# A change to a kernel

A Trainium2 kernel in raw Bass. Each change is traced through the code before it is run; then its result is given, and at the end why.

## The inputs

From the reference program:

~~~python
D_MODEL = 1024
BATCH = 1
SEQ = 512
DEPTH = 2
CTX_LEN = 256
GRID_W = 64
N_EVEN = (DEPTH + 1) // 2
N_ODD = DEPTH // 2
EPS = 1e-6
D_FOURIER = D_MODEL // 2
N_FOURIER_GROUPS = 4
FOURIER_GROUP_DIM = D_FOURIER // N_FOURIER_GROUPS
D_HYENA = D_MODEL // 2
HYENA_EMB_DIM = 33
HYENA_BANDS = (HYENA_EMB_DIM - 1) // 2
HYENA_FILTER_WIDTH = 64
HYENA_TARGET = 1e-2
HYENA_FAST_DECAY_PCT = 0.3
HYENA_SLOW_DECAY_PCT = 1.5
HYENA_MIN_DECAY = math.log(HYENA_TARGET) / HYENA_FAST_DECAY_PCT
HYENA_MAX_DECAY = math.log(HYENA_TARGET) / HYENA_SLOW_DECAY_PCT
MLA_HEADS = 16
Q_LORA_RANK = 256
KV_LORA_RANK = 128
QK_NOPE_DIM = 64
QK_ROPE_DIM = 32
V_HEAD_DIM = 64
QK_HEAD_DIM = QK_NOPE_DIM + QK_ROPE_DIM
ROPE_THETA = 10000.0
Q_BLOCK = 128
D_FF = 2816
N_MEM = 256
DA_HEADS = 4
DA_HEAD_DIM = 64
DA_V_DIM = 2 * DA_HEAD_DIM
DA_WIDTH = DA_HEADS * DA_V_DIM
HG_HEADS = 4
HG_DK = 128
HG_DV = 128
HG_WIDTH = HG_HEADS * HG_DV
HG_CHUNK = 64
HG_MIN_FORGET = 1e-20
MX_HEADS = 4
CONV_W = 3
def setup_inputs(seed=0):
    out = dict(first_inputs(seed))
    for name, value in second_inputs(seed + 1).items():
        if name != "x":
            out[name + "_2"] = value
    return out
def setup_inputs(seed=0):
    import zlib
    import numpy as np
    out = dict(_drawn_inputs(seed))
    spreads = {}
    factors = {'ctx': 3.252,
     'norm1': 7.996,
     'norm2': 33.733,
     'b_mod': 3.244,
     'ffn_conv_b': 64.0,
     'hy_conv_b': 8.0,
     'hy_filt_b1': 8.0,
     'hy_filt_b2': 8.0,
     'hy_filt_b3': 8.0,
     'hy_freq': 8.0,
     'mla_q_a_norm': 63.108,
     'mla_kv_a_norm': 64.0,
     'mla_q_norm': 58.258,
     'mla_k_norm': 64.0,
     'da_lambda_2': 3.129,
     'da_norm_g_2': 33.149,
     'hg_lb_fwd_2': 8.0,
     'hg_lb_bwd_2': 8.0,
     'hg_norm_g_2': 29.293,
     'conv_b_2': 6.651,
     'mem_2': 4.727,
     'w_mem_kv_2': 4.661}
    for name, (base, spread) in spreads.items():
        noise = np.random.default_rng([zlib.crc32(name.encode()), seed]).standard_normal(out[name].shape)
        drawn = base * np.exp(spread * noise) if base else spread * noise
        out[name] = __import__('jax').numpy.asarray(drawn.astype(out[name].dtype))
    for name, factor in factors.items():
        out[name] = (out[name] * factor).astype(out[name].dtype)
    return out
~~~

## The kernel

This version passes the check below. Parts that the changes do not touch are left out, as marked.

~~~python
import math
from contextlib import ExitStack
from functools import partial
from itertools import chain, count
import numpy as np
import concourse.bass as bass
from concourse import mybir
ALU = mybir.AluOpType
ACT = mybir.ActivationFunctionType
AX = mybir.AxisListType.X
F32 = mybir.dt.float32
F32R = mybir.dt.float32r
# ... lines 13 to 15 left out
S = 512
# ... lines 17 to 51 left out
    def at(self, *key):
        if not Steps.counted:
            return self.sem, self.value.get(key, 0)
        return self.sem, self.value[key]
# ... lines 56 to 68 left out
class Banks:
# ... lines 70 to 75 left out
    def claim(self, pool, n):
        self.pools[pool] = [x for x in self.turn if x not in self.kept][:n]
        self.kept.update(self.pools[pool])
    def take_in(self, pool, *key):
        b = self.pools[pool].pop(0)
        self.pools[pool].append(b)
        self.former[key], self.holder[b], self.place[key] = self.holder[b], key, b
        return b
    def release(self, pool):
        for b in self.pools.pop(pool):
            self.kept.discard(b)
            self.turn.remove(b)
            self.turn.append(b)
    def take(self, *key):
        b = next(x for x in self.turn if x not in self.kept)
        self.turn.remove(b)
        self.turn.append(b)
        self.former[key], self.holder[b] = self.holder[b], key
        self.place[key] = b
        return b
    def hold(self, *key):
        b = next((x for x in self.kept if self.holder[x][0] == key[0]), None)
        if b is None:
# ... lines 99 to 107 left out
    def free(self, *key):
        before = self.former[key]
        if before is None:
            return None, 0
        return self.empty[before] if Steps.counted else (None, 0)
class Nothing:
    def __getattr__(self, name):
        return self
    def __call__(self, *args, **kw):
        return self
# ... lines 118 to 120 left out
    def wait_ge(self, sem, value):
        if value > self.met.get(id(sem), 0):
            self.met[id(sem)] = value
            self.e.wait_ge(sem, value)
# ... lines 125 to 144 left out
class Ring:
    def __init__(self, tile, sems):
        self.tile, self.sems, self.splits = tile, sems, []
        self.order, self.place, self.freed, self.beside = [], {}, {}, {}
# ... lines 149 to 161 left out
    def next(self):
        self.p += 1
        self.ask(self.p + SPLITS)
        return self.p - 1
    def here(self, name):
        at = self.beside.setdefault(self.n, [])
# ... lines 168 to 180 left out
class Group:
    def __init__(self, key, units):
        self.key, self.units = key, units
        self.last, self.kt = units[-1][0], units[-1][2]
class Linear:
    def __init__(self, ring, name):
        self.ring, self.name, self.groups = ring, name, []
    def group(self, key, srcs):
        units = []
        for src, n, k0, k1 in srcs:
            units.append((len(self.ring.splits), k0, k1))
            self.ring.splits.append((src, n))
        self.groups.append(Group(key, units))
# ... lines 194 to 200 left out
    def crossed(self, src, n, kt, per):
        units = [[] for _ in range(n)]
        for a in range(0, kt, per):
            for x in range(n):
                units[x].append((len(self.ring.splits), a, a + per))
                self.ring.splits.append((src[x][:, a * 128:(a + per) * 128], per * 128))
        self.groups += [Group(x, u) for x, u in enumerate(units)]
        return self
def last_of(gen):
    for _ in gen:
        pass
def program(nc, dr, out):
    ctx = ExitStack()
    with ctx:
# ... lines 215 to 227 left out
        sm = sb("sm", [128, 448])
# ... lines 229 to 231 left out
        T = sb("T", [128, NT, 512])
# ... lines 233 to 236 left out
        AR = nc.alloc_sbuf_tensor_at("AR", [128, ARENA], F32, offset=base)
# ... lines 238 to 241 left out
        bank = Banks()
        ring = Ring(ringt, [sem(f"ring{i}_landed") for i in range(SLOTS)])
        works = {}
        for w_ in ("split", "mod", "norm", "lin", "filt", "four", "hyena", "ffn", "mla", "att", "turn", "da", "mem",
# ... lines 246 to 248 left out
        hy, fw, mla, att, trn, da, mem, hg, st0 = (works[x] for x in ("hyena", "ffn", "mla", "att", "turn", "da", "mem",
# ... lines 250 to 257 left out
        def buf(off, *dims):
            n = 1
            for d in dims:
                n *= d
            assert off + n <= ARENA, (off, n)
            a = AR[:, off:off + n]
            if len(dims) == 2:
                a = a.rearrange("p (a b) -> p a b", a=dims[0])
            elif len(dims) == 3:
                a = a.rearrange("p (a b c) -> p a b c", a=dims[0], b=dims[1])
            return a
        def hx(k):
# ... lines 270 to 272 left out
        halves = (hx, hc)
# ... lines 274 to 296 left out
        L_tok, L_mq, L_hg, L_hv, L_mix, L_ffb = [], [], [], [], [], []
        for l_ in range(2):
# ... lines 299 to 302 left out
            L_mq.append(Linear(ring, f"mq{l_}").rows(dr["w_in_feat"][l_], 12, 16, 8))
            L_hg.append(Linear(ring, f"hg{l_}").rows(dr["w_in_feat"][l_], 0, 12, 8))
# ... lines 305 to 310 left out
        def cast_to(act, upto):
            while ring.cast <= min(upto, len(ring.splits) - 1):
                p = ring.cast
                ring.cast += 1
                n = ring.splits[p][1]
                r = ring.place.get(p, 0)
                act.wait_ge(*ring.landed(r))
                if p >= SPLITS:
                    act.wait_ge(*split.pe.at("used", p - SPLITS))
                act.copy(WH[:, p % SPLITS, 0:n], ring.ap(r)).then_inc(*split.a.up("high", p))
# ... lines 321 to 329 left out
        def pair_pe(pe, L, ins, pair):
            opened = []
            for g in pair:
                streams = ins(g)
                (p, k0, k1), = g.units
                assert ring.next() == p and (k0, k1) == (0, g.kt)
                opened.append((g, streams, [bank.take(L.name, g.key, i) for i in range(len(streams))], p))
            for k in range(pair[0].kt):
                c = slice(k * 128, k * 128 + 128)
                for g, streams, bs, p in opened:
# ... lines 340 to 342 left out
                    for i, (get, N, ready) in enumerate(streams):
# ... lines 344 to 347 left out
                        for done in ready(k):
                            pe.wait_ge(*done)
# ... lines 350 to 354 left out
        def unit_pe(pe, L, g, unit, streams, bs, order=None):
            p, k0, k1 = unit
            order = range(k0, k1) if order is None else order
            assert ring.next() == p
            pe.wait_ge(*split.g.at("low", p))
            for k in order:
                c = slice((k - k0) * 128, (k - k0) * 128 + 128)
                high, low = WH[:, p % SPLITS, c], WL[:, p % SPLITS, c]
                first, last = k0 == 0 and k == order[0], k1 == g.kt and k == order[-1]
                for i, (get, N, ready) in enumerate(streams):
                    o = PS[bs[i]][:, 0:N]
                    xh, xl = get(k)
                    if first:
                        pe.wait_ge(*bank.free(L.name, g.key, i))
                    for done in ready(k):
                        pe.wait_ge(*done)
                    pe.matmul(o, high, xh, first, False)
                    pe.matmul(o, high, xl, False, False)
                for i, (get, N, ready) in enumerate(streams):
                    m = pe.matmul(PS[bs[i]][:, 0:N], low, get(k)[0], False, last)
            m.then_inc(*split.pe.up("used", p))
        def linear_pe(pe, L, ins, beside=None, groups=None, front=0):
            groups = L.groups if groups is None else groups
            if front:
                pair_pe(pe, L, ins, groups[:front])
                for _ in range(front):
                    if beside is not None:
                        next(beside, None)
            for g in groups[front:]:
                streams = ins(g)
                bs = [bank.take(L.name, g.key, i) for i in range(len(streams))]
                for unit in g.units:
                    unit_pe(pe, L, g, unit, streams, bs)
                if beside is not None:
                    next(beside, None)
        def token_tiles_pe(pe, L, g, ready):
            bs = [bank.take(L.name, g.key, t) for t in range(4)]
            bank.kept.update(bs)
            for p, k0, k1 in g.units:
                assert ring.next() == p
                pe.wait_ge(*split.g.at("low", p))
                for k in range(k0, k1):
                    c = slice((k - k0) * 512, (k - k0) * 512 + 512)
                    high, low = WH[:, p % SPLITS, c], WL[:, p % SPLITS, c]
                    for done in ready(k):
                        pe.wait_ge(*done)
                    xh, xl = hx(k)
# ... lines 402 to 413 left out
        def token_pe(pe, L, g, ready):
            last_of(token_tiles_pe(pe, L, g, ready))
# ... lines 416 to 450 left out
        def adaln_pe(pe, chunks):
# ... lines 452 to 458 left out
            for c in chunks:
                rows_pe(pe, c)
                if before is not None:
# ... lines 462 to 469 left out
        def adaln_v(dve, chunks):
            before = None
            for c in chunks:
                if before is not None:
# ... lines 474 to 486 left out
        def some_a(act, c0, n, waits=()):
            for done in waits:
                act.wait_ge(*done)
# ... lines 490 to 493 left out
        def scales_v(dve, i, name, part):
            dve.wait_ge(*mod.v.now())
            for s in range(2):
                d = sm[:, 80 + 8 * s:88 + 8 * s]
# ... lines 498 to 500 left out
        def first_sums_a(act, name, src, N, r):
            for k in range(8):
                if k >= 4:
                    act.wait_ge(*nm.v.at("first", name, k - 4 if k > 4 else 1))
                act.activation(T[:, 2 + k % 4 if k else r, 0:N], src(k), ACT.Square).then_inc(*nm.a.up("square", name, k))
        def first_sums_v(dve, name, N, r):
            dve.wait_ge(*nm.a.at("square", name, 0))
            for k in range(1, 8):
                dve.wait_ge(*nm.a.at("square", name, k))
                dve.wait_ge(*nm.v.now())
                dve.tensor_tensor(T[:, r, 0:N], T[:, r, 0:N], T[:, 2 + k % 4, 0:N], ALU.add).then_inc(
                    *nm.v.up("first", name, k))
        def first_sums_pe(pe, name, N, r):
            b = bank.take("sum", name)
            pe.wait_ge(*bank.free("sum", name))
            pe.wait_ge(*nm.v.at("first", name, 7))
# ... lines 517 to 529 left out
        def gather_g(pool, name, k, acc, src, N, done):
            pool.wait_ge(*done)
# ... lines 532 to 536 left out
        def quarters_pe(pe, b, at, src, N, first, last):
            w = N // 4
            for g in range(4):
                m = pe.matmul(PS[b][32 * g:32 * g + 32, at:at + w], ones[:, 0:32], src[:, g * w:g * w + w], first, last)
            return m
        def whole_pe(pe, name, N, at, shared=None):
# ... lines 543 to 563 left out
        def mod_streams(name, i, part, gains):
            res = []
            for s in range(2):
                res.append(Stream(name + "xc"[s], lambda k, s=s: xs[s][:, k, :], (S, SC)[s],
                                  lambda k, s=s: sm[:, 80 + 8 * s + k:81 + 8 * s + k],
# ... lines 569 to 577 left out
        def parts_v(dve, name, sts, inplace=False):
# ... lines 579 to 588 left out
            for q in sts:
                dve.wait_ge(*(nm.pe.at("whole", q.name) if q.r is None else nm.v.at("inverse", q.name)))
            dve.wait_ge(*nm.v.now())
            for j, (k, s) in enumerate(items):
# ... lines 593 to 597 left out
                root = ps("whole", q.name)[:, 0:q.N] if q.r is None else T[:, q.r, 0:q.N]
                up = nm.v.up("scaled", name, j) if k < 7 or q.r is not None else bank.emptied(("whole", q.name), nm.v, "scaled",
# ... lines 600 to 646 left out
        def ln_sums_a(act, q, n, done):
            if n == 0:
                act.activation(spare[:, :], ones[:, 0:1], ACT.Sqrt).then_inc(*nm.a.up())
            act.wait_ge(*done)
# ... lines 651 to 653 left out
        def ln_sums_g(pool, q, n, done):
            if n < 7:
                gather_g(pool, q.name, n, 6, X[:, n, :], S, done)
                gather_g(pool, q.name + "2", n, 7, T[:, 4 + n % 2, :], S, nm.a.at("square", q.name, n))
        OFF = 2
        def ln_pe(pe, q, done):
            name = q.name
            mean, first, second = (bank.take(x, name) for x in ("mean", "first", "sum"))
            for x in ("mean", "first", "sum"):
# ... lines 663 to 665 left out
            quarters_pe(pe, first, 0, T[:, 6, :], S, True, False)
            pe.wait_ge(*nm.g.at("add", name + "2", 6))
            quarters_pe(pe, second, 0, T[:, 7, :], S, True, False)
            pe.wait_ge(*done)
            quarters_pe(pe, first, 0, X[:, 7, :], S, False, True).then_inc(*nm.pe.up("first total", name))
# ... lines 671 to 690 left out
        def mean_a(act, q):
            act.wait_ge(*nm.pe.at("first total", q.name))
            act.activation(T[:, 2, 0:128], ps("first", q.name)[:, 0:128], ACT.Square, scale=1.0 / D).then_inc(
                *bank.emptied(("first", q.name), nm.a, "square of mean", q.name))
# ... lines 695 to 779 left out
        def filter_v(dve):
# ... lines 781 to 792 left out
            dve.tensor_copy(sm[:, 76:80], sm[:, 64:68].bitcast(I32)).then_inc(*filt.v.up())
            ang = sm[:, 160:192].rearrange("p (a b) -> p a b", a=4)
            dve.wait_ge(*filt.v.now())
            dve.tensor_tensor(ang, sm[:, 76:80].unsqueeze(2).to_broadcast([128, 4, 8]),
                              sm[:, 68:76].unsqueeze(1).to_broadcast([128, 4, 8]), ALU.mult).then_inc(*filt.v.up())
            sine_v(dve, ("cos",), sm[:, 96:128], sm[:, 160:192], sm[:, 192:224], 1)
            sine_v(dve, ("sin",), sm[:, 128:160], sm[:, 160:192], sm[:, 192:224], 0)
        def filter_a(act):
# ... lines 801 to 806 left out
            for x, at in (("cos", 96), ("sin", 128)):
                act.wait_ge(*filt.v.at("angle", x))
                act.activation(sm[:, at:at + 32], sm[:, at:at + 32], ACT.Sin).then_inc(*filt.a.up("sine", x))
        def in_dst(n, s):
            return fbuf((O_U, O_X0, O_X1, O_VV)[n // 4], n % 4, s)
        def in_pe(pe, beside):
            sts = mod_streams("n0", 0, 0, "norm1")
            linear_pe(pe, L_in, lambda g: [(halves[s], (S, SC)[s], parts_done("n0", sts, s)) for s in range(2)], beside,
                      front=2)
            next(beside, None)
        def in_a(act, beside):
            for g in L_in.groups:
                n = g.key
                cast_to(act, g.last + 2)
                next(beside, None)
# ... lines 822 to 829 left out
            cast_to(act, L_in.groups[-1].last + 3)
            next(beside, None)
        def in_v(dve, beside):
            for g in L_in.groups:
                n = g.key
                next(beside, None)
# ... lines 836 to 844 left out
            next(beside, None)
# ... lines 846 to 858 left out
        rn = sm[:, 192:200].rearrange("p (s c) -> p s c", s=2)
# ... lines 860 to 863 left out
        def turn_u_pe(pe, s):
            L, LT = LEN[s]
            pe.wait_ge(*lin.v.at("in end"))
# ... lines 867 to 872 left out
        def tables_pe(pe):
# ... lines 874 to 879 left out
            pe.wait_ge(*lin.a.at("in end"))
# ... lines 881 to 1000 left out
        def sizes_v(dve):
            dve.wait_ge(*hy.pe.at("sizes"))
            dve.reciprocal(sm[:, 192:200], ps("sizes")[:, 0:8]).then_inc(*bank.emptied(("sizes",), hy.v, "rn"))
# ... lines 1004 to 1061 left out
        def product(eng, steps, i, half, p, u, v, beside=iter(())):
# ... lines 1063 to 1067 left out
            next(beside, None)
# ... lines 1069 to 1134 left out
        def mixer_pe(pe, side):
# ... lines 1136 to 1157 left out
            last_of(side)
        def mixer_v(dve, side):
# ... lines 1160 to 1183 left out
            last_of(side)
        def mixer_a(act, side):
# ... lines 1186 to 1209 left out
            last_of(side)
# ... lines 1211 to 1217 left out
        def high_a(act, s, ks):
            for k in ks:
                act.wait_ge(*four.v.at("y", 4 * s + k) if k < 4 else hy.v.at("out", s, k - 4))
                for done in out_free(k, s):
                    act.wait_ge(*done)
# ... lines 1223 to 1229 left out
        def out_pe(pe):
            linear_pe(pe, L_out, lambda g: [(halves[s], (S, SC)[s], out_ready(s)) for s in range(2)], front=2)
            norm_pe(pe, ["n1x", "n1c"], 10)
        def out_a(act):
# ... lines 1234 to 1236 left out
            for g in L_out.groups:
                cast_to(act, g.last + 2)
                residual_a(act, L_out, g, g.key, ["n1x", "n1c"])
            cast_to(act, g.last + 3)
# ... lines 1241 to 1273 left out
        def ffn_pe(pe, L, ready, beside=None):
            def ins(g):
                if g.key[0] == "up":
                    return [(halves[s], (S, SC)[s], ready(s)) for s in range(L.nst)]
# ... lines 1278 to 1280 left out
            linear_pe(pe, L, ins, beside, front=2)
        def ffn_a(act, L, cw, cb, val_conv, down_a, end=lambda: None, beside=iter(())):
            slots = 8 if L.nst == 2 else 12
            for x, g in enumerate(L.groups):
                if x:
                    next(beside, None)
                cast_to(act, g.last + 2)
# ... lines 1288 to 1302 left out
                for s in range(L.nst):
# ... lines 1304 to 1307 left out
                    else:
                        if n >= slots:
                            x = max(x for x in range(len(L.sizes)) if L.bounds[x] <= n - slots)
# ... lines 1311 to 1313 left out
            end()
            cast_to(act, g.last + 3)
        def ffn_v(dve, L, cw, val_conv, down_v, beside=iter(())):
            for x, g in enumerate(L.groups):
                if x:
                    next(beside, None)
# ... lines 1320 to 1347 left out
        def ffn_g(pool, L, down_g, end=lambda: None):
# ... lines 1349 to 1352 left out
            end()
# ... lines 1354 to 1361 left out
        def ffn1_a(act, L, sums):
# ... lines 1363 to 1365 left out
            ffn_a(act, L, lambda j, n: col("ffn_conv_w", 66 * L.i + 22 * j + n),
                  lambda n: col("ffn_conv_b", 22 * L.i + n), False, down, beside=spread(adaln_a(act, BESIDE[L.i])))
# ... lines 1368 to 1372 left out
        def last_ffn_a(act, L, q, cw, cb, val_conv, beside=iter(())):
# ... lines 1374 to 1376 left out
            ffn_a(act, L, cw, cb, val_conv, down, lambda: mean_a(act, q), beside)
# ... lines 1378 to 1388 left out
        tabs = sm[:, 320:448].rearrange("p (a b) -> p a b", a=4)
# ... lines 1390 to 1396 left out
        rq, nrq = (sm[:, x:x + 32].rearrange("p (g i) -> p g i", g=2) for x in (0, 32))
        st = sm[:, 224:256]
        st2, meanq = sm[:, 160:184], sm[:, 256:272]
        fk, scratch24 = sm[:, 272:296], sm[:, 296:320]
        SCALE = 96 ** -0.5
        sq, KP = buf(7360, 4, 512), buf(9408, 768)
        epsq, rkv, epsk, mkv = sm[:, 200:204], sm[:, 204:210], sm[:, 210:216], sm[:, 216:222]
        def low_rank_pe(pe):
            sts = mod_streams("n2", 1, 0, "norm1")
            def ready(s):
                return parts_done("n2", sts, s)
            linear_pe(pe, L_a, lambda g: [(halves[s], (S, SC)[s], ready(s)) for s in range(1 + (g.key == 2))], front=2)
# ... lines 1409 to 1435 left out
        def low_rank_a(act):
            for g in L_a.groups:
                cast_to(act, g.last + 2)
# ... lines 1439 to 1451 left out
            cast_to(act, g.last + 3)
# ... lines 1453 to 1686 left out
        def sums(i):
            return st[:, (i % 4) * 8:(i % 4) * 8 + 8]
# ... lines 1689 to 1692 left out
        def lat_scores_pe(pe, i, j):
# ... lines 1694 to 1697 left out
            b = bank.take_in(f"scores{j}", "ls", i, j)
# ... lines 1699 to 1787 left out
        def latent(heads, last_mod, front, turn, back, values, high, banks=lambda: None):
# ... lines 1789 to 1791 left out
            last_of(last_mod)
            banks()
            beside = iter(())
            for i in range(71):
                if i < 64 and i % 16 == 0:
                    last_of(beside)
                    beside = heads(i // 16 + 1) if i < 48 else iter(())
# ... lines 1799 to 1806 left out
                if i % 16 >= 1:
                    next(beside, None)
                if 55 <= i < 62:
                    high(i - 55)
        def latent_pe(pe):
            def banks():
                bank.claim("scores0", 2)
                bank.claim("scores1", 1)
# ... lines 1815 to 1820 left out
            latent(lambda n: heads_pe(pe, n), adaln_pe(pe, range(20, 22)), lambda i: lat_scores_pe(pe, i, 0),
                   lambda i: lat_turn_pe(pe, i), back, values, Nothing(), banks)
            bank.release("scores0")
            bank.release("scores1")
            bank.kept.clear()
        def latent_v(dve):
# ... lines 1827 to 1837 left out
            latent(lambda n: heads_v(dve, n), adaln_v(dve, range(20, 22)), Nothing(), Nothing(), back, values, high)
        def latent_a(act):
# ... lines 1840 to 1845 left out
            latent(lambda n: heads_a(act, n), adaln_a(act, range(20, 22)), Nothing(), lambda i: lat_turn_a(act, i), back,
                   lambda v, part: lat_values_a(act, v, part), high)
        def latent_g(pool):
            none_ = Nothing()
# ... lines 1850 to 1852 left out
            latent(lambda n: heads_g(pool, n), iter(()), none_, none_, back, none_, none_)
        def mla_out_pe(pe):
            linear_pe(pe, L_o, lambda g: [(mixed, S, lambda k: [trn.v.at("o", k)])], front=2)
            norm_pe(pe, ["n3x"], 22)
        def mla_out_a(act):
            for g in L_o.groups:
                cast_to(act, g.last + 2)
                residual_a(act, L_o, g, g.key, ["n3x"])
            cast_to(act, g.last + 3)
# ... lines 1862 to 1866 left out
                rest_to(pool, g.last + 2)
                residual_g(pool, g.key, ["n3x"])
            rest_to(pool, g.last + 3)
        class Attention:
            def __init__(self, name, q, keys, vals, scale, o, wdt, P, PT, ready):
                self.name, self.q, self.keys, self.vals, self.scale, self.o = name, q, keys, vals, scale, o
# ... lines 1873 to 1885 stand in the diff
            for j, kap in enumerate(A.keys(i)):
                dve.wait_ge(*att.pe.at("scores", A.name, i, j))
                dve.tensor_reduce(s8[:, j:j + 1], ps("s", A.name, i, j)[:, 0:kap.shape[1]], AX, ALU.max).then_inc(
                    *att.v.up())
            dve.wait_ge(*att.v.now())
            if n == 2:
# ... lines 1892 to 1896 left out
        def exp_a(act, A, i):
# ... lines 1898 to 1907 left out
        def turn_pe(pe, A, i):
# ... lines 1909 to 1916 left out
        def turn_a(act, A, i):
# ... lines 1918 to 1923 left out
        def turn_v(dve, A, i):
# ... lines 1925 to 1930 left out
        def values_pe(pe, A, i):
# ... lines 1932 to 1940 left out
        def values_v(dve, A, i):
# ... lines 1942 to 1951 left out
        def plus_v(dve, L, g, n, first, kept):
# ... lines 1953 to 1955 left out
            if first:
# ... lines 1957 to 1960 left out
        def ln_stream(name, gname, bname, at):
            return Stream(name, lambda k: X[:, k, :], S, lambda k: col(gname, at + k), lambda k: col(bname, at + k), hx)
# ... lines 1963 to 1972 left out
        qt, kt_, vt = buf(0, 4, 512), buf(2048, 4, 512), buf(4096, 4, 512)
        qT2, kT2 = buf(6144, 4, 512), buf(8192, 4, 512)
        scr2 = buf(10240, 512)
        P0, P1 = buf(0, 3, 512), buf(1536, 3, 512)
        PT2 = buf(3072, 2, 512)
# ... lines 1978 to 1984 stand in the diff
            for h in range(4):
                for x, (src, dst) in enumerate(((qt, qT2), (kt_, kT2))):
                    b = bank.take("qk", l, h, x)
                    pe.wait_ge(*bank.free("qk", l, h, x))
                    pe.wait_ge(*da.v.at("rotated", l))
                    for t in range(4):
                        m = pe.transpose(PS[b][:, t * 128:t * 128 + 128], src[:, t, h * 128:h * 128 + 128], ident[:, :])
                    m.then_inc(*da.pe.up("turn", l, h, x))
        def tok_a(act, l):
            for g in L_tok[l].groups:
                cast_to(act, g.last + 2)
                for t in range(4):
# ... lines 1997 to 2007 stand in the diff
            dve.wait_ge(*da.a.at("tok", l, 1, 3))
            cos = sm[:, 96:128].rearrange("p (a b) -> p a b", a=4).unsqueeze(2).to_broadcast([128, 4, 8, 8])
            sin = sm[:, 128:160].rearrange("p (a b) -> p a b", a=4).unsqueeze(2).to_broadcast([128, 4, 8, 8])
            s1 = scr2[:, 0:256].rearrange("p (a b c) -> p a b c", a=4, b=8)
            s2 = scr2[:, 256:512].rearrange("p (a b c) -> p a b c", a=4, b=8)
# ... lines 2013 to 2027 left out
            dve.tensor_reduce(sm[:, 76:78], lp, AX, ALU.add).then_inc(*da.v.up("lam sums", l))
            dve.wait_ge(*da.a.at("lam", l))
            dve.tensor_tensor(sm[:, 78:79], sm[:, 77:78], sm[:, 76:77], ALU.subtract).then_inc(*da.v.up())
            dve.wait_ge(*da.v.now())
            dve.tensor_scalar(sm[:, 78:79], sm[:, 78:79], -lam_init, None, ALU.add).then_inc(*da.v.up("lam", l))
        def tok_g(pool, l):
            for g in L_tok[l].groups:
                rest_to(pool, g.last + 2)
            rest_to(pool, g.last + 3)
        def da_pe(pe, l, stage, i):
# ... lines 2038 to 2044 stand in the diff
                    pe.matmul(PS[b][:, :], qT2[64 * d:64 * d + 64, h, c:c + 128], kT2[64 * d:64 * d + 64, h, :], True,
                              True).then_inc(*da.pe.up("scores", l, i, d))
            elif stage == 3:
                b = bank.take("dt", l, i)
                pe.wait_ge(*bank.free("dt", l, i))
                pe.wait_ge(*da.v.at("mixed", l, i))
                for j in range(4):
                    m = pe.transpose(PS[b][:, j * 128:j * 128 + 128], P0[:, i % 3, j * 128:j * 128 + 128], ident[:, :])
                m.then_inc(*da.pe.up("flip", l, i))
            elif stage == 4:
                b = bank.take("dv", l, i)
                pe.wait_ge(*bank.free("dv", l, i))
                pe.wait_ge(*da.a.at("flip", l, i))
                for j in range(4):
                    m = pe.matmul(PS[b][:, 0:128], PT2[:, i % 2, j * 128:j * 128 + 128], vt[:, j, h * 128:h * 128 + 128],
                                  j == 0, j == 3)
                m.then_inc(*da.pe.up("values", l, i))
        def da_v(dve, l, stage, i):
            s8 = st[:, (i % 4) * 8:(i % 4) * 8 + 8]
            if stage == 1:
                for d in range(2):
                    dve.wait_ge(*da.pe.at("scores", l, i, d))
                    dve.tensor_reduce(s8[:, d:d + 1], ps("ds", l, i, d)[:, :], AX, ALU.max).then_inc(*da.v.up())
                dve.wait_ge(*da.v.now())
                dve.tensor_scalar(s8[:, 2:4], s8[:, 0:2], -0.125, None, ALU.mult).then_inc(*da.v.up("max", l, i))
            elif stage == 2:
                dve.wait_ge(*da.a.at("exp", l, i, 1))
                dve.reciprocal(s8[:, 6:8], s8[:, 4:6]).then_inc(*da.v.up())
                dve.wait_ge(*da.v.now())
                dve.wait_ge(*da.v.at("lam", l))
                dve.tensor_tensor(s8[:, 7:8], s8[:, 7:8], sm[:, 78:79], ALU.mult).then_inc(*da.v.up())
                dve.tensor_scalar(P0[:, i % 3, :], P0[:, i % 3, :], s8[:, 6:7], None, ALU.mult).then_inc(*da.v.up())
                dve.wait_ge(*da.v.now())
                dve.scalar_tensor_tensor(P0[:, i % 3, :], P1[:, i % 3, :], s8[:, 7:8], P0[:, i % 3, :], ALU.mult,
                                         ALU.add).then_inc(*da.v.up("mixed", l, i))
        def da_a(act, l, stage, i):
            s8 = st[:, (i % 4) * 8:(i % 4) * 8 + 8]
            if stage == 1:
                act.wait_ge(*da.v.at("max", l, i))
                act.wait_ge(*da.a.at("turned", l, 3))
                act.wait_ge(*da.v.at("turned", l, 3))
                if i >= 3:
                    act.wait_ge(*da.pe.at("flip", l, i - 3))
                for d, Pc in ((0, P0), (1, P1)):
                    act.activation(Pc[:, i % 3, :], ps("ds", l, i, d)[:, :], ACT.Exp, bias=s8[:, 2 + d:3 + d], scale=0.125,
                                   accum_out=s8[:, 4 + d:5 + d]).then_inc(
                        *bank.emptied(("ds", l, i, d), da.a, "exp", l, i, d))
            elif stage == 3:
                act.wait_ge(*da.pe.at("flip", l, i))
                if i >= 2:
                    act.wait_ge(*da.pe.at("values", l, i - 2))
                act.copy(PT2[:, i % 2, :], ps("dt", l, i)[:, :]).then_inc(
                    *bank.emptied(("dt", l, i), da.a, "flip", l, i))
            elif stage == 4:
                h = i // 4
                act.wait_ge(*da.pe.at("values", l, i))
                act.copy(MIXD[:, i % 4, h * 128:h * 128 + 128], ps("dv", l, i)[:, 0:128]).then_inc(
                    *bank.emptied(("dv", l, i), da.a, "out", l, i))
        def mem_keys_pe(pe, l, between):
            for n in range(4):
# ... lines 2105 to 2108 left out
                pe.wait_ge(*lds[f"mem{l}"])
# ... lines 2110 to 2113 left out
                m.then_inc(*ring.frees(r, mem.pe, "mk", l, n))
        def mem_values_pe(pe, l, between=lambda: None):
            bs = [bank.take("mv", l, t) for t in range(2)]
            for q in range(4):
# ... lines 2118 to 2127 left out
                m.then_inc(*ring.frees(r, mem.pe, "mv", l, q))
        def mem_keys_a(act, l):
            for n in range(4):
                act.wait_ge(*mem.pe.at("mk", l, n))
                act.copy(mk[:, n, :], ps("mk", l, n)[:, 0:SC]).then_inc(*bank.emptied(("mk", l, n), mem.a, "mk", l, n))
        def mem_values_a(act, l):
            for t in range(2):
                act.wait_ge(*mem.pe.at("mv", l, 3))
                act.copy(mv[:, t, :], ps("mv", l, t)[:, :]).then_inc(*bank.emptied(("mv", l, t), mem.a, "mv", l, t))
        def mem_pe(pe, l, ready):
            if l == 0:
                mem_values_pe(pe, l)
                yield
# ... lines 2141 to 2146 stand in the diff
                yield
            for g in L_mq[l].groups:
                cast_to(act, g.last + 2)
# ... lines 2150 to 2176 stand in the diff
            squares = buf(6144, 512).rearrange("p (a b) -> p a b", a=4)
            sizes, factors, tmp = sm[:, 256:272], sm[:, 272:288], sm[:, 296:312]
            dve.wait_ge(*da.a.at("out", l, 15))
            for h in range(4):
                x3 = MIXD[:, :, h * 128:h * 128 + 128]
                dve.wait_ge(*da.v.now())
                dve.tensor_tensor(squares, x3, x3, ALU.mult).then_inc(*da.v.up())
                dve.wait_ge(*da.v.now())
                dve.tensor_reduce(sizes[:, 4 * h:4 * h + 4], squares, AX, ALU.add).then_inc(*da.v.up())
                yield
            dve.wait_ge(*da.v.now())
            dve.tensor_scalar(sizes, sizes, 1.0 / 128, EPS, ALU.mult, ALU.add).then_inc(*da.v.up())
            inverse_root_v(dve, da, factors, sizes, tmp, (1.0 - lam_init) ** -2)
            yield
            for h in range(4):
                for t in range(4):
                    x = MIXD[:, t, h * 128:h * 128 + 128]
                    dve.scalar_tensor_tensor(x, x, factors[:, 4 * h + t:4 * h + t + 1], rows[:, g0:g0 + 128], ALU.mult,
                                             ALU.mult).then_inc(*da.v.up())
                da.v.mark("normed", "d", l, h)
                yield
# ... lines 2198 to 2202 left out
        def halves_at(first, step, n, half):
            return bass.AP(tensor=first.tensor, offset=first.offset,
                           ap=[first.ap[0], [2 * half, n], [step + half, 2], [1, half]])
# ... lines 2206 to 2209 left out
        def totals(half, slot, h, odd):
            step = 2048 // half
            at = TOTS[half] + slot * step + h * (512 // half) + odd
            first = AR[:, at:at + 1]
            return first, step
        def other_halves(half, h, query):
            first, step = totals(half, 1 if query else 0, h, 1)
            return bass.AP(tensor=first.tensor, offset=first.offset,
                           ap=[first.ap[0], [2, 256 // half], [step - 1, 2], [0, half]])
        def bounds_v(dve, l):
            for d, name in enumerate(("hg_lb_fwd_2", "hg_lb_bwd_2")):
                a = [pv[:, PCOLS[name] + 4 * j:PCOLS[name] + 4 * j + 4] for j in range(2)]
                m, e0, e1 = sm[:, 176:180], sm[:, 180:184], sm[:, 184:188]
# ... lines 2223 to 2234 left out
                lb = sm[:, 160 + 4 * d:164 + 4 * d]
# ... lines 2236 to 2243 left out
                dve.tensor_scalar(sm[:, 168 + 4 * d:172 + 4 * d], lb, -1.0, 1.0, ALU.mult, ALU.add).then_inc(*hg.v.up())
        def bounds_a(act, l):
            for d in range(2):
                act.wait_ge(*hg.v.at("lb", l, d))
                act.activation(sm[:, 180:188], sm[:, 180:188], ACT.Exp).then_inc(*hg.a.up("lb", l, d))
        def gates_v(dve, l):
            for n in range(8):
                d, h = n // 4, n % 4
                dve.wait_ge(*hg.a.at("sigmoid", l, n))
                dve.tensor_scalar(FG[:, n, :], FG[:, n, :], sm[:, 168 + n:169 + n], sm[:, 160 + n:161 + n], ALU.mult,
# ... lines 2254 to 2264 left out
        def totals_v(dve, l, first, last):
            for n in range(first, last):
# ... lines 2267 to 2271 left out
                        dve.tensor_tensor(AR[:, at + slot * 1024:at + slot * 1024 + 1024], f[:, d, :, 0], f[:, d, :, 1],
                                          ALU.mult).then_inc(*hg.v.up())
                else:
                    src = AR[:, former:former + 2 * w].rearrange("p (x s) -> p x s", s=2)
                    dve.wait_ge(*hg.v.now())
# ... lines 2277 to 2283 stand in the diff
            for g in L_hg[l].groups:
                cast_to(act, g.last + 2)
                act.wait_ge(*split.pe.at("used", g.last))
                o, key = ps(L_hg[l].name, g.key, 0)[:, :], (L_hg[l].name, g.key, 0)
                if g.key < 4:
# ... lines 2289 to 2296 left out
        def recur_in_g(pool, l):
            for g in L_hg[l].groups:
                rest_to(pool, g.last + 2)
        HV_TILES = (2, 2, 2, 2, 2, 2, 2, 1, 1)
        def units_at(l, at):
            first, last = sum(HV_TILES[:at]), sum(HV_TILES[:at + 1])
            begun, ended = [], None
            for x, g in enumerate(L_hv[l].groups):
                begun += [p for p, k0, k1 in g.units if first <= 8 * x + k0 < last]
                if first < 8 * x + 8 <= last:
                    ended = g
            return begun, ended
        def hv_pe(pe, l, ready):
            for g in L_hv[l].groups:
                yield from token_tiles_pe(pe, L_hv[l], g, ready)
        def hv_a(act, l, at):
            begun, g = units_at(l, at)
            for p in begun:
                cast_to(act, p + 2)
            if g is None:
# ... lines 2317 to 2506 left out
        def sizes_of(h):
            return sm[:, 176 + 4 * (h % 2):180 + 4 * (h % 2)]
# ... lines 2509 to 2555 left out
        def mix_pe(pe, l):
            L, streams = L_mix[l], [(mixed, S, lambda k: [trn.v.at("mix", l, k)])]
            two = [(g, [bank.take(L.name, g.key, 0)]) for g in L.groups[0:2]]
            for g, bs in two:
                unit_pe(pe, L, g, g.units[0], streams, bs, (4, 5, 0, 1, 2, 3))
            for k in range(8, 12):
                mix_turn_pe(pe, l, k)
            for g, bs in two:
                unit_pe(pe, L, g, g.units[1], streams, bs)
            if l == 0:
                ring.here("mem1")
            linear_pe(pe, L, lambda g: streams, groups=L.groups[2:])
        def mix_a(act, l, q):
            cast_to(act, L_mix[l].groups[0].units[0][0] + 2)
            for k in range(8, 12):
                mix_high_a(act, l, k)
            for g in L_mix[l].groups:
                cast_to(act, g.last + 2)
                ln_sums_a(act, q, g.key, lin.v.at("res", L_mix[l].name, g.key, 0))
            mean_a(act, q)
            cast_to(act, g.last + 3)
# ... lines 2577 to 2581 left out
        def mix_g(pool, l, q):
            rest_to(pool, L_mix[l].groups[0].units[0][0] + 2)
# ... lines 2584 to 2599 left out
        def tensor(pe):
# ... lines 2601 to 2609 left out
            last_of(side)
# ... lines 2611 to 2621 left out
            mla_out_pe(pe)
            ring.here("mem0")
            sts = mod_streams("n3", 1, 3, "norm2")[0:1]
            ffn_pe(pe, L_ffn1, lambda s: parts_done("n3", sts, s), spread(adaln_pe(pe, BESIDE[1])))
            ln_pe(pe, ln_in, lin.v.at("res", L_ffn1.name, L_ffn1.groups[-1].key, 0))
            mem_keys_pe(pe, 0, lambda: whole_pe(pe, ln_in.name, S, 0))
# ... lines 2628 to 2636 stand in the diff
                           lambda h: far_pe(pe, l, h), lambda h: recur_out_pe(pe, l, h), lambda h: iter(()),
                           lambda k: mix_turn_pe(pe, l, k))
                mix_pe(pe, l)
                ln_pe(pe, ln_1[l], lin.v.at("res", L_mix[l].name, 7, 0))
                if l == 0:
                    mem_keys_pe(pe, 1, lambda: whole_pe(pe, ln_1[0].name, S, 0))
# ... lines 2643 to 2650 left out
        def vector(dve):
# ... lines 2652 to 2661 left out
            last_of(adaln_v(dve, range(0, 4)))
# ... lines 2663 to 2665 left out
            lin.v.mark("in end")
# ... lines 2667 to 2676 left out
            latent_v(dve)
            mla_out_v(dve)
            scales_v(dve, 1, "norm2", 4)
            norm_v(dve, "n3", mod_streams("n3", 1, 3, "norm2")[0:1], 22, 1)
            ffn1_v(dve, L_ffn1)
# ... lines 2682 to 2691 stand in the diff
                           lambda h: finish_v(dve, l, h), lambda k: mix_low_v(dve, l, k))
                mix_v(dve, l, ins_of[l].name)
                ln_v(dve, ln_1[l])
                ffb_v(dve, l, ln_1[l].name)
                if l == 0:
# ... lines 2697 to 2704 left out
        def scalar(act):
# ... lines 2706 to 2712 left out
            act.wait_ge(*nm.v.at("first", "n0x", 7))
# ... lines 2714 to 2721 left out
            cast_to(act, 1)
            last_of(side)
            parts_a(act, "n0", sts)
            cast_to(act, SPLITS - 1)
            in_a(act, filter_a(act))
            lin.a.mark("in end")
# ... lines 2728 to 2734 left out
            latent_a(act)
            mla_out_a(act)
            norm_a(act, "n3", mod_streams("n3", 1, 3, "norm2")[0:1], 22, 1)
            last_ffn_a(act, L_ffn1, ln_in, lambda j, n: col("ffn_conv_w", 66 + 22 * j + n),
                       lambda n: col("ffn_conv_b", 22 + n), False, spread(adaln_a(act, BESIDE[1])))
# ... lines 2740 to 2749 stand in the diff
                           lambda h: finish_a(act, l, h), lambda k: mix_high_a(act, l, k))
                mix_a(act, l, ln_1[l])
                ln_a(act, ln_1[l], (lambda: mem_keys_a(act, 1)) if l == 0 else lambda: None)
                ffb_a(act, l)
                if l == 0:
# ... lines 2755 to 2759 left out
        def gpsimd(pool):
# ... lines 2761 to 2776 left out
            for l in range(2):
                tok_g(pool, l)
                for g in L_mq[l].groups:
# ... lines 2780 to 2782 left out
                none_ = Nothing()
                recurrence(lambda at: hv_g(pool, l, at), none_, lambda lev, h: level_g(pool, l, lev, h), none_, none_, lambda h: iter(()), none_)
                mix_g(pool, l, ln_1[l])
                last_ffn_g(pool, L_ffb[l], ln_2[l])
        def sync(sp):
# ... lines 2788 to 2792 left out
            for r in range(len(ring.order) + 1):
                for name in ring.beside.get(r, ()):
                    if name == "inputs":
                        sp.dma_start(rows[:, :], dr["rows"]).then_inc(*lds["rows"])
                        sp.dma_start(sm[:, 64:68].bitcast(I32), dr["pos"]).then_inc(*lds["pos"])
                        sp.dma_start(sm[:, 68:76], dr["invf2"]).then_inc(*lds["invf"])
# ... lines 2799 to 2817 left out
        none = Nothing()
# ... lines 2819 to 2965 left out
~~~

## The check

Each version is built for the chip and then run in the instruction-level simulator with its race detector on. The run must end, and the outputs must be finite and agree with the reference within bounds. A version can fail by a data race, a semaphore race, a deadlock, NaN or inf, wrong values, a read of memory that it has not written, or a refusal by the build. The simulator fills memory that was never written with NaN and refuses most reads of bytes that still belong to an earlier tile.

## Change 1, to the kernel above

~~~diff
--- before.py
+++ after.py
@@ -1873,13 +1873,12 @@
                 self.wdt, self.P, self.PT, self.ready = wdt, P, PT, ready
                 self.nk = sum(x.shape[1] for x in keys(0)) // 128
             def stats(self, i):
-                return st[:, (i % 4) * 8:(i % 4) * 8 + 8]
+                return stm[:, (i % 4) * 8:(i % 4) * 8 + 8]
         def scores_pe(pe, A, i):
             for j, kap in enumerate(A.keys(i)):
-                b = bank.take("s", A.name, i, j)
+                b = bank.take_in("s", "s", A.name, i, j)
                 pe.wait_ge(*bank.free("s", A.name, i, j))
-                for done in A.ready:
-                    pe.wait_ge(*done)
+                pe.wait_ge(*A.ready(i))
                 pe.matmul(PS[b][:, 0:kap.shape[1]], A.q(i), kap, True, True).then_inc(*att.pe.up("scores", A.name, i, j))
         def exp_v(dve, A, i):
             s8, n = A.stats(i), len(A.keys(i))
@@ -1978,7 +1977,8 @@
         mq = [buf(10752, 3, 512)[:, j, :] for j in range(3)] + [buf(26624, 512)]
         mk = buf(24576, 4, 256)
         mv = buf(25600, 2, 512)
-        PM, PTM = buf(0, 2, 256), buf(512, 2, 256)
+        PM, PTM = (T[:, x, :].rearrange("p (a b) -> p a b", a=2) for x in range(2))
+        stm = sm[:, 0:32]
         def tok_pe(pe, l, ready):
             for g in L_tok[l].groups:
                 token_pe(pe, L_tok[l], g, ready)
@@ -1997,11 +1997,11 @@
                     act.wait_ge(*split.pe.at("used", g.last))
                     act.copy((qt, kt_, vt)[g.key][:, t, :], ps(L_tok[l].name, g.key, t)[:, :]).then_inc(
                         *bank.emptied((L_tok[l].name, g.key, t), da.a, "tok", l, g.key, t))
-            cast_to(act, g.last + 3)
             for h in range(4):
                 act.wait_ge(*da.pe.at("turn", l, h, 1))
                 act.copy(kT2[:, h, :], ps("qk", l, h, 1)[:, :]).then_inc(
                     *bank.emptied(("qk", l, h, 1), da.a, "turned", l, h))
+            cast_to(act, g.last + 3)
             act.wait_ge(*da.v.at("lam sums", l))
             act.activation(sm[:, 76:78], sm[:, 76:78], ACT.Exp).then_inc(*da.a.up("lam", l))
         def tok_v(dve, l):
@@ -2038,7 +2038,7 @@
             h, c = i // 4, (i % 4) * 128
             if stage == 0:
                 for d in range(2):
-                    b = bank.take("ds", l, i, d)
+                    b = bank.take_in("ds", "ds", l, i, d)
                     pe.wait_ge(*bank.free("ds", l, i, d))
                     pe.wait_ge(*da.a.at("turned", l, 3))
                     pe.wait_ge(*da.v.at("turned", l, 3))
@@ -2141,6 +2141,9 @@
             for g in L_mq[l].groups:
                 linear_pe(pe, L_mq[l], lambda g: [(hx, S, ready)], groups=[g])
                 yield
+            for g in L_hg[l].groups[0:2]:
+                unit_pe(pe, L_hg[l], g, g.units[0], [(hx, S, ready)], [bank.take_in("first", L_hg[l].name, g.key, 0)])
+                yield
         def mem_a(act, l):
             if l == 0:
                 mem_values_a(act, l)
@@ -2150,27 +2153,32 @@
                 act.wait_ge(*split.pe.at("used", g.last))
                 act.copy(mq[g.key - 12], ps(L_mq[l].name, g.key, 0)[:, :]).then_inc(
                     *bank.emptied((L_mq[l].name, g.key, 0), mem.a, "mq", l, g.key))
+                if g is L_mq[l].groups[-1]:
+                    cast_to(act, g.last + 3)
                 yield
-        def diff(run, beside, stages=(4, 3, 2, 1, 0)):
-            for t in range(20):
+        def attentions(l, own, memory, beside, stages, later, lag=False, end=lambda: None):
+            slots, late = ((0, 2, 6, 10, 14, 17, 20), 4) if l == 0 else ((0, 4, 8, 12, 17, 19), 2)
+            for t in range(late + 19):
+                if t - 1 in slots and lag and t > 1:
+                    next(beside, None)
                 for stage in stages:
                     if 0 <= t - stage < 16:
-                        run(stage, t - stage)
-                if t % 4 == 0:
+                        own(stage, t - stage)
+                if t == 1 and lag:
+                    next(beside, None)
+                if t == 15:
+                    end()
+                for stage in later:
+                    if 0 <= t - late - stage < 16:
+                        memory(stage, t - late - stage)
+                if t in slots and not lag:
                     next(beside, None)
             last_of(beside)
         def mem_attention(l):
             return Attention(f"m{l}", lambda i: mq[i // 4][:, (i % 4) * 128:(i % 4) * 128 + 128],
                              lambda i: [mk[:, i // 4, :]], lambda i, j: mv[:, j, (i // 4) * 128:(i // 4) * 128 + 128],
                              128 ** -0.5, lambda i: MIXX[:, i % 4, (i // 4) * 128:(i // 4) * 128 + 128], 128, PM, PTM,
-                             [mem.a.at("mq", l, 15)])
-        def memory(run, beside, stages=(3, 2, 1, 0)):
-            for t in range(19):
-                for stage in stages:
-                    if 0 <= t - stage < 16:
-                        run(stage, t - stage)
-                next(beside, None)
-            last_of(beside)
+                             lambda i: mem.a.at("mq", l, 12 + i // 4))
         def da_norm_v(dve, l):
             lam_init = 0.8 - 0.6 * math.exp(-0.3 * l)
             g0 = ROWS["da_norm_g_2"] + 128 * l
@@ -2277,7 +2285,7 @@
                     dve.tensor_tensor(AR[:, at:at + w], src[:, :, 0], src[:, :, 1], ALU.mult).then_inc(*hg.v.up())
                 hg.v.mark("totals", l, n)
         def recur_in_pe(pe, l, ready):
-            linear_pe(pe, L_hg[l], lambda g: [(hx, S, ready)])
+            linear_pe(pe, L_hg[l], lambda g: [(hx, S, ready)], groups=L_hg[l].groups[2:])
         def recur_in_a(act, l):
             bounds_a(act, l)
             act.wait_ge(*da.v.at("normed", "d", l, 3))
@@ -2628,9 +2636,15 @@
             for l in range(2):
                 ready = parts_done(ins_of[l].name, [ins_of[l]], 0, True)
                 tok_pe(pe, l, ready)
-                diff(lambda stage, i: da_pe(pe, l, stage, i), mem_pe(pe, l, ready))
                 A = mem_attention(l)
-                memory(lambda stage, i: (scores_pe, Nothing(), turn_pe, values_pe)[stage](pe, A, i), iter(()))
+                bank.claim("ds", 4)
+                bank.claim("s", 1)
+                attentions(l, lambda stage, i: da_pe(pe, l, stage, i),
+                           lambda stage, i: (scores_pe, Nothing(), turn_pe, values_pe)[stage](pe, A, i),
+                           mem_pe(pe, l, ready), (4, 3, 0), (3, 2, 0), False,
+                           lambda: [bank.release("ds"), bank.claim("first", 2)])
+                bank.release("s")
+                bank.release("first")
                 recur_in_pe(pe, l, ready)
                 hv = hv_pe(pe, l, ready)
                 recurrence(lambda at: [next(hv) for _ in range(HV_TILES[at])], lambda h: equal_pe(pe, l, h), lambda lev, h: level_pe(pe, l, lev, h),
@@ -2682,10 +2696,10 @@
             ln_v(dve, ln_in)
             for l in range(2):
                 tok_v(dve, l)
-                diff(lambda stage, i: da_v(dve, l, stage, i), iter(()), (1, 2))
                 A = mem_attention(l)
-                memory(lambda stage, i: (Nothing(), exp_v, turn_v, values_v)[stage](dve, A, i), da_norm_v(dve, l),
-                       (1, 3))
+                attentions(l, lambda stage, i: da_v(dve, l, stage, i),
+                           lambda stage, i: (Nothing(), exp_v, turn_v, values_v)[stage](dve, A, i), iter(()), (1, 2), (1, 3))
+                last_of(da_norm_v(dve, l))
                 recur_in_v(dve, l)
                 none_ = Nothing()
                 recurrence(lambda at: hv_v(dve, l, at), lambda h: keys_v(dve, l, 0, h), lambda lev, h: level_v(dve, l, lev, h), lambda h: gain_v(dve, l, h), none_,
@@ -2740,10 +2754,10 @@
             ln_a(act, ln_in, lambda: mem_keys_a(act, 0))
             for l in range(2):
                 tok_a(act, l)
-                diff(lambda stage, i: da_a(act, l, stage, i), mem_a(act, l))
                 A = mem_attention(l)
-                memory(lambda stage, i: (Nothing(), exp_a, turn_a, Nothing())[stage](act, A, i), iter(()))
-                cast_to(act, L_mq[l].groups[-1].last + 3)
+                attentions(l, lambda stage, i: da_a(act, l, stage, i),
+                           lambda stage, i: (Nothing(), exp_a, turn_a, Nothing())[stage](act, A, i), mem_a(act, l),
+                           (4, 3, 1), (2, 1), True)
                 recur_in_a(act, l)
                 recurrence(lambda at: hv_a(act, l, at), lambda h: equal_a(act, l, h), lambda lev, h: level_a(act, l, lev, h),
                            lambda h: far_a(act, l, h), lambda h: recur_out_a(act, l, h),
~~~

### Trace

1. Hunks in order.
- `stats` moves from `st` (sm 224:256) to `stm` (sm 0:32). `scores_pe` takes from pool "s" and waits on the single pair `A.ready(i)`.
- `PM, PTM` move from AR 0:1024 to `T[:, 0]` and `T[:, 1]`.
- `tok_a`: `cast_to(act, g.last + 3)` now follows the four `turned` copies.
- `da_pe` stage 0 takes from pool "ds".
- `mem_pe` gains two `L_hg` groups in pool "first". `mem_a` gains a cast after its last group.
- `diff` and `memory` are merged into `attentions`. `ready` becomes mq group `12 + i // 4`.
- `recur_in_pe` skips two groups.
- PE claims ds 4 and s 1. At t = 15 it releases ds and claims "first" 2.
- DVE runs `da_norm_v` after both attentions. ACT runs own stages (4, 3, 1), memory (2, 1), with lag.

2. Shapes. `T[:, x, :]` is [128, 512], so with a=2 it becomes [128, 2, 256], the same as `buf(0, 2, 256)`. The move is needed, because `P0` covers AR 0:1536 and the two attentions now overlap. `stm` is separate from the `s8` of `da_v` in `st`; it overlays `rq`, whose MLA use is over once `mla_out_pe` consumes the mixed heads. Could a normalisation still read T[:, 0]? Memory scores need an mq product, whose matmuls wait `ready(k)` for all parts of the stream. The first write of `PM` comes after those scores. The lines that use T in the normalisation are partly left out, but the chain orders them before `PM`.

3. Does memory read mq before it exists? For l = 0 the PE slots are 0, 2, 6, 10, 14, 17, 20: mem values, mq 12 to 15, then hg 0 and 1. Memory scores i come at t = 4 + i, so i = 0, 4, 8, 12 come at t = 4, 8, 12, 16, after slots 2, 6, 10, 14. For l = 1, mq comes at 0, 4, 8, 12 and scores at t = 2, 6, 10, 14. The wait `mem.a.at("mq", l, 12 + i // 4)` closes it for both.

4. Does ACT copy mq in time? With lag, the l = 0 copies come at t = 1 (values), 3, 7, 11, 15. Score 12 at PE t = 16 needs the copy at ACT t = 15, which is first in that trip. It needs PE slot 14. No cycle here. For l = 1 the copies come at 1, 5, 9, 13, also ahead of use.

5. The cast order. The `turned` copies wait for PE transposes of `src`, which need `rotated` from DVE and no weight split. The delayed cast therefore holds nothing those transposes need. The mq product on PE slot 0 comes later and finds its cast in `tok_a`. The new cast in `mem_a` follows `split.pe.at("used", g.last)` and covers hg 2, the first group left to `recur_in_pe`; the two hg groups of `mem_pe` are covered by the `cast_to(act, g.last + 2)` of the last mq group. This closes.

6. PSUM banks in a middle trip. PSUM has 8 banks; ds holds 4, s holds 1, leaving at most 3, called f. In trip t PE takes in the order dv(t-4), dt(t-3), then memory values, memory turn. The memory `take` lines in `turn_pe` and `values_pe` are left out; each stage writes its own PSUM result, and the only pools now claimed are ds, s and later first, so each is counted as one ordinary take. With three banks, dv(t+1) reuses the bank of dt(t), emptied by ACT in own stage 3 of trip t. The turn of trip t reuses dv(t), emptied by ACT's first own stage of trip t. No cycle.

7. The ds pool in a middle trip. Scores i take two of four banks, last held by scores i-2. `exp(i-2)` is ACT own stage 1 in trip i-1, while PE issues scores i in trip i. ACT trip i-1 asks only for PE work of trips up to i-1. This closes.

8. The s pool has one bank. At PE t = 15, l = 0, score 11 waits for exp 10, in ACT t = 15. That follows turn copy 9, whose PE transpose stands before score 11 in PE's trip (order 3, 2, 0). This closes too.

9. Trip 15 on PE. The own stages are dv 11, dt 12, and scores 15 into the last two ds banks. After 32 `take_in` calls the pool list is oldest first: d0 = (14, 0), d1 = (14, 1), d2 = (15, 0), d3 = (15, 1). `end()` runs `release("ds")`, which appends d0, d1, d2, d3 to the tail of `turn`. Then `claim("first", 2)` picks the first two unkept entries of `turn`. Those are two of the f banks, since they stand ahead of the released ones. What is left for `take` is f3, d0, d1, d2, d3 in that order.

10. Takes after that. Trip 15: memory values takes f3, memory turn takes d0. d0 is emptied by `exp` 14 d 0, in ACT trip 15 own stage 1, ahead of ACT's memory stages, so it is met. Trip 16 on PE with own order (4, 3, 0): dv 12 takes d1, emptied by `exp` 14 d 1, also met. dt 13 takes d2, whose holder is ("ds", l, 15, 0).

11. Can dt 13 get its bank? PE stage 3 has `pe.wait_ge(*bank.free("dt", l, i))`, and `free` returns `self.empty[before]`, set by `bank.emptied(("ds", l, i, d), da.a, "exp", l, i, d)` for i = 15, d = 0. That activation is ACT own stage 1 in trip 16. ACT's order in trip 16 is (4, 3, 1): own(4, 12), own(3, 13), own(1, 15). own(3, 13) begins with `act.wait_ge(*da.pe.at("flip", l, i))` for i = 13, which is incremented by the last transpose into dt 13. PE waits for exp 15; ACT waits for flip 13 before it reaches exp 15. Both queues are in order for these instructions (the Trainium skill's TensorE page, "TensorE: Matmul & The Clock Gate", has matmuls strict FIFO and ScalarE strict FIFO), so neither can pass its own wait.

12. Does the count depend on the hidden part? If some other bank were still kept, f would have 2 entries, both claimed by "first". Then values takes d0, turn d1, and dv 12 takes d2. ACT own(4, 12) waits for `values` 12 ahead of exp 15, giving the same cycle one stage earlier. If a memory stage took two banks, d2 would also be reached earlier, by dv 12 or the memory turn. Only a memory stage that takes no bank at all would avoid it. For l = 1, late is 2, but trip 15 still runs both memory stages (i = 10 and 11), so the counts repeat.

13. Remaining places. The hg groups at PE t = 17 and 20 (l = 0) or 17 and 19 (l = 1) follow the claim at 15. `da_norm_v` still starts with `da.a.at("out", l, 15)`, and its squares in AR 6144 lie over `qT2`, finished by then. `recur_in_pe` takes the rest of the groups in ring order. No further fault appears.

14. Ranking. The deciding fault is the early handback of the ds banks at t = 15: the bank of scores 15 goes to dt 13 while ACT still has flip 13 ahead of exp 15. It is fixed by program order, independent of timing, and is met in layer l = 0. The forecast is a deadlock between PE and ACT.

Verdict before the run: it deadlocks (chance of passing: 10 in 100).

### Result

The version deadlocked.

~~~text
DeadlockException: Deadlock detected!
simulate(): machine quiescent with 37 timeline(s) still parked — deadlock:
  core 0 I-10883: parked on SemWait { wait: SyncWait { sync_type: semaphore, id: 155, ant_name: Some("da_scalar"), wait_mode: sem_ge_imm, wait_value: Some(75), wait_reg: None }, receive_overhead_ns: 12 }
  core 0 I-20890: parked on SemWait { wait: SyncWait { sync_type: semaphore, id: 145, ant_name: Some("att_matmuls"), wait_mode: sem_ge_imm, wait_value: Some(304), wait_reg: None }, receive_overhead_ns: 7 }
  core 0 I-25276: parked on SemWait { wait: SyncWait { sync_type: semaphore, id: 153, ant_name: Some("da_matmuls"), wait_mode: sem_ge_imm, wait_value: Some(67), wait_reg: None }, receive_overhead_ns: 8 }
[cut]
~~~

## Trying a fix

Step 11 found it. `da_scalar` 75 is 17+13+14+30+1, the first half of exp 15, awaited by dt 13; `da_matmuls` 67 is 8+13+14+32, flip 13, awaited by ACT. The release must follow dt 13; `t == 16` does that and precedes slot 17. The message is cut.

~~~diff
--- before.py
+++ after.py
@@ -2167,5 +2167,5 @@
                 if t == 1 and lag:
                     next(beside, None)
-                if t == 15:
+                if t == 16:
                     end()
                 for stage in later:
~~~

With three ordinary banks, dt 13 still takes one of those. After the release the memory stages take the third ordinary bank and a bank of exp 14; dt 14 takes that of exp 15, which ACT reaches in trip 16 without needing dt 14. Both layers use "first" only from trip 17. The open risk is a second fault in the later hg groups or the recurrence, whose lines are partly left out; the printed order makes a pass likely. Chance of passing: 88 in 100.

The patched version passed the check.

The run confirms that with `t == 16` the check passes in both layers; the patched version was not run on a chip. The patch cures the fault. "The release must follow dt 13" is too strong: by the printed code ACT could instead reach `exp` 15 before `flip` 13, which is untried. "With three ordinary banks" rests partly on left-out `take` lines. Only the handback comes a trip later; both attentions still overlap.

## Why change 1 failed

The deciding rule is in the code: `free` waits for the former holder's `emptied`. Before the change the scores took banks by `bank.take`, which put them at the tail of all unkept banks, so `dt` 13 met older ones. The Trainium skill's page "TensorE: Matmul & The Clock Gate" states in-order matmuls and a strict FIFO on ScalarE, so a chip would hang too (not run).

The trace in hindsight. The forecast was right, and steps 9 to 11 decided it. Step 5 is false for layer 0 in "The mq product on PE slot 0": there slot 0 runs `mem_values_pe`, and mq 12 comes at slot 2; its conclusion stands. Step 6 rested on left-out `take` lines in the memory stages; the wait on `exp` 15 fits its count of one bank each. Steps 2 and 8 also leaned on left-out lines. The patched version settles `PM` in T and the single s bank for the simulator, and with them the mq order and the moved casts of steps 3 to 5. Step 14 names no second fault, and the run showed none.

To carry over. When a pool of PSUM banks is handed back inside a pipelined loop, walk the rotation forward from the release. For each take that gets a released bank, check that the engine emptying it does not first wait, directly or through another engine, for that take's own result or for anything queued behind that take.
